# A change to a kernel

A Trainium2 kernel in raw Bass. Each change is traced through the code before it is run; then its result is given, and at the end why.

## The inputs

From the reference program:

~~~python
D_MODEL = 1024
BATCH = 1
SEQ = 1024
DEPTH = 1
N_MIXERS = 4
EPS = 1e-6
LN_EPS = 1e-5
CHUNK = 128
D_FF = 4 * D_MODEL
GM_WIDTH = 2 * D_MODEL
GM_GROUPS = 8
GM_GDIM = GM_WIDTH // GM_GROUPS
S5_WIDTH = D_MODEL
S5_GROUP = 16
S5_GROUPS = S5_WIDTH // S5_GROUP
S5_STATE = 64
S5_DT_MIN = 1e-3
S5_DT_MAX = 1e-1
RET_HEADS = max(4, D_MODEL // 256)
RET_DK = D_MODEL // RET_HEADS
RET_DV = 2 * RET_DK
RET_QD = RET_HEADS * RET_DK
RET_VD = RET_HEADS * RET_DV
ROPE_BASE = 10000.0
SC_WIDTH = D_MODEL
CONV_WIDTH = 3
kernel_name = "interleaved_hybrid_gmlp_s5_retnet_shortconv"
~~~

The reference program's inputs, by name, type and shape:

~~~text
x: float32 [1, 1024, 1024]
norm1_g: float32 [1, 1024]
norm2_g: float32 [1, 1024]
mlp_w1: float32 [1, 1024, 4096]
mlp_w2: float32 [1, 4096, 1024]
final_g: float32 [1024]
a_w_in: float32 [1, 1024, 4096]
a_ln_g: float32 [1, 2048]
a_ws: float32 [1, 8, 128, 128]
a_bs: float32 [1, 8, 128]
a_w_out: float32 [1, 2048, 1024]
b_w_in: float32 [0, 1024, 1024]
b_log_dt: float32 [0, 64]
b_a_re: float32 [0, 64, 64]
b_a_im: float32 [0, 64, 64]
b_b_re: float32 [0, 64, 64, 16]
b_b_im: float32 [0, 64, 64, 16]
b_c_re: float32 [0, 64, 16, 64]
b_c_im: float32 [0, 64, 16, 64]
b_d: float32 [0, 1024]
b_w_glu: float32 [0, 1024, 2048]
c_w_in: float32 [0, 1024, 6144]
c_gn_g: float32 [0, 2048]
c_w_out: float32 [0, 2048, 1024]
d_w_in: float32 [0, 1024, 3072]
d_conv_w: float32 [0, 3, 1, 1024]
d_w_out: float32 [0, 1024, 1024]
~~~

## The kernel

This version passes the check below. Parts that the changes do not touch are left out, as marked.

~~~python
from contextlib import ExitStack
import concourse.bass as bass
from concourse import mybir
F32 = mybir.dt.float32
F32R = mybir.dt.float32r
ALU = mybir.AluOpType
ACT = mybir.ActivationFunctionType
P = 128
T = 1024
D = 1024
W = 2 * D
F = 4 * D
GROUPS = 8
NB = 512
MT = T // P
KT = D // P
JT = W // P
BANKS = 8
QT = NB // P
WARM_UP = 4
EPS = 1e-6
LN_EPS = 1e-5
SINGLES = 8
DOUBLES = 3
SUMMED = [2, 3, 4, 5, 6, 7]
S_SINGLE = ["a11", "a12", "s2", "s1", "s3", "s4", "a22"]
S_DOUBLE = ["a11", "s1", "s2", "s4", "s3", "a12", "a22"]
COMBOS = ["a12", "s2", "s1", "s3", "s4", "a22"]
REGIONS = ["a11", "a12", "a22", "s2", "s3", "s4", "s1"]
OUT_ORDER = [0, 1, 2, 4, 3, 5, 6, 7]
READY = [(0, 1), (2, 4), (3, 5, 6), (7,)]
BLOCKS = ["c11", "c22", "c12", "c21"]
CHAIN_START = {0, 1, 3}
CHAIN_START_DOUBLE = {0, 1, 5}
def kind(n):
    return "v" if n < 2 else "u" if n < 4 else "hid"
def slot(n, pos):
    return 7 * n + pos + (7 if n >= 4 else 0)
def slot_double(d, pos):
    return 28 + pos if d == 0 else 63 + 7 * (d - 1) + pos
def unit(n, pos, k):
    return 4 * (7 * n + pos) + k + (56 if n >= 4 else 0)
def unit_double(d, pos, k):
    return (112 if d == 0 else 280 + 56 * (d - 1)) + 8 * pos + k
def done(u):
    return u + 2
def t_sum(n, i):
    return 4 * n + i + 1 + (8 if n >= 4 else 0)
def t_sum_double(d, i):
    return (16 if d == 0 else 40 + 8 * (d - 1)) + i + 1
def acted_count(n, blk, m):
    i = BLOCKS.index(blk)
    return (12 * n if n < 4 else 48 + 16 * (n - 4)) + 4 * i + m + 1
def relu_count(n, blk, m):
    return 12 * (n - 4) + 4 * BLOCKS.index(blk) + m + 1
def block_piece(n, blk, m):
    return 16 * n + 4 * BLOCKS.index(blk) + m + 1
def norm_count(n, blk, m):
    return 16 * (n - 2) + 4 * ["c11", "c12", "c22", "c21"].index(blk) + m + 1
def s_sum(n, i):
    return 4 * SUMMED.index(n) + i + 1
def stored(s, n):
    return 16 * (SUMMED.index(n) + (0 if s in ("s1", "s2") and n > 3 else 1))
def places(n):
    odd = n in (1, 3, 4, 6)
    return {"b11": 2 if odd else 0, "b21": 3 if odd else 1, "b12": 0 if odd else 2, "b22": 1 if odd else 3}
def trunk(nc, x, norm1_g, norm2_g, mlp_w1, mlp_w2, final_g, a_w_in, a_ln_g, a_ws, a_bs, a_w_out, out):
# ... lines 68 to 74 left out
    with ExitStack() as ctx:
        def at(name, shape, offset, dt=F32):
            return nc.alloc_sbuf_tensor_at(name, shape, dt, offset=offset)
        def sem(name):
            return ctx.enter_context(nc.semaphore(name))
        BASE = 4224
        REGION = 16384
        HALF = 8192
# ... lines 83 to 87 left out
        def region(name):
            return BASE + REGION * REGIONS.index(name)
# ... lines 90 to 103 left out
        def view(offset, blocks):
            first = (offset - BASE) // 2048
            return memory[:, first:first + blocks, :]
# ... lines 107 to 128 left out
        def tiny(name, shape):
            size = 4
            for s in shape[1:]:
                size *= s
            t = at(name, shape, tiny_at[0])
            tiny_at[0] += (size + 31) // 32 * 32
            return t
# ... lines 136 to 158 left out
        ps = ctx.enter_context(nc.psum_tensor("banks", [P, BANKS, NB], F32))
        sums_dram = nc.dram_tensor("sums", [len(SUMMED), 7, P, QT * NB], F32).ap()
        v_dram = nc.dram_tensor("v_blocks", [2, 4, P, QT * NB], F32).ap()
        y_dram = nc.dram_tensor("y_blocks", [4, P, QT * NB], F32).ap()
        def sums_of(n, s):
            return sums_dram[SUMMED.index(n), REGIONS.index(s)].rearrange("p (k s) -> p k s", s=NB)
        def v_of(n, blk):
            return v_dram[n, BLOCKS.index(blk)].rearrange("p (k s) -> p k s", s=NB)
        def y_of(blk):
            return y_dram[BLOCKS.index(blk)].rearrange("p (k s) -> p k s", s=NB)
# ... lines 169 to 176 left out
        def weight_double(d, h, b):
            kb, fb = int(b[1]) - 1, int(b[2]) - 1
            source, first = (w_out_v, 8 * h) if d == 0 else (w2_v, 16 * (d - 1) + 8 * h)
            return source[:, first + 4 * kb:first + 4 * kb + 4, NB * fb:NB * (fb + 1)]
        def summed_of(d, h):
            return (2, 4, 6)[d] + h
# ... lines 183 to 211 left out
        s_summed = sem("s_summed")
# ... lines 213 to 236 left out
        def set_of(s):
            return range(4 * (s % 2), 4 * (s % 2) + 4)
        def chain_set(n):
            return set_of(slot(n, 0))
        def other_set(n):
            return set_of(slot(n, 1))
        def left_buffer(d, half):
            turn = half + (14 if d == 2 else 0)
            return turn % 3
        def left_index(d, half):
            b = left_buffer(d, half)
            if b == 2:
                return (region("a22") - BASE) // 2048
            return (q_at - BASE) // 2048 + 4 * ((0 if d == 0 else 2) + b)
        def right_index(pos):
            place = {0: "s2", 1: "s2", 2: "s1", 3: "s4", 4: "s3", 5: "s2", 6: "s1"}[pos]
            return (region(place) - BASE) // 2048
        def left_first(d, pos, k):
            return left_buffer(d, 2 * pos + k // 4) == 2
        def pair_of(d, pos, k):
            i = left_index(d, 2 * pos + k // 4) + k % 4
            j = right_index(pos) + k
            i, j = min(i, j), max(i, j)
            return memory[:, i:j + 1:j - i, :]
        Y_FINAL = {"c12": 3, "c22": 4, "c11": 5, "c21": 6}
        def filled(eng, what, bank):
            eng.wait_ge(full[bank], fill[what, bank] + 1)
        def emptied(eng, what, bank):
            eng.wait_ge(drained[bank], fill[what, bank] + 1)
        def y_final(eng, blk):
            for bank in set_of(slot_double(0, Y_FINAL[blk])):
                emptied(eng, ("double", 0, Y_FINAL[blk]), bank)
        def combo_high_count(n, s):
            return (10 if n == 4 else 0) + 4 + COMBOS.index(s) + 1
        def combo_low_count(n, s):
            return (10 if n == 4 else 0) + 4 + COMBOS.index(s) + 1
        block = ctx.enter_context(nc.Block())
        @block.tensor
        def _(pe):
            def begin_fill(what, bank):
                fill[what, bank] = fills[bank]
                if fills[bank]:
                    pe.wait_ge(drained[bank], fills[bank])
                fills[bank] += 1
            def products(bank, stat_high, stat_low, mov_high, mov_low, start, stop, begins):
# ... lines 282 to 285 left out
                nc.tensor.matmul(ps[:, bank, :], stat_high, mov_low, start=False, stop=False, skip_group_check=True)
                last = nc.tensor.matmul(ps[:, bank, :], stat_low, mov_high, start=False, stop=stop,
                                        skip_group_check=True)
                if stop:
                    last.then_inc(full[bank], 1)
            def single_unit(n, pos, k):
                s = S_SINGLE[pos]
# ... lines 293 to 310 left out
                        products(bank, ring_high[e][:, c], ring_low[e][:, c], high[s][:, k, :], low[s][:, k, :],
                                 start, stop, m == 0)
            def double_unit(d, pos, k):
                pe.wait_ge(low_done, unit_double(d, pos, k) + 1)
                e = (k + 2) % 4
                left, right = (0, 1) if left_first(d, pos, k) else (1, 0)
                for m in range(4):
                    bank = set_of(slot_double(d, pos))[m]
                    if k == 0:
                        begin_fill(("double", d, pos), bank)
                    c = slice(m * P, (m + 1) * P)
                    products(bank, pair_high[e][:, left, c], pair_low[e][:, left, c],
                             pair_high[e][:, right, :], pair_low[e][:, right, :],
                             k == 0 and pos in CHAIN_START_DOUBLE, k == 7, m == 0)
            def last_units():
                for m in range(4):
                    bank = set_of(slot_double(2, 6))[m]
                    c = slice(m * P, (m + 1) * P)
                    for k in range(4, 8):
                        if m == 0:
                            pe.wait_ge(low_done, unit_double(2, 6, k) + 1)
                        e = (k + 2) % 4
                        left, right = (0, 1) if left_first(2, 6, k) else (1, 0)
                        products(bank, pair_high[e][:, left, c], pair_low[e][:, left, c],
                                 pair_high[e][:, right, :], pair_low[e][:, right, :], False, k == 7, m == 0)
            def mini(n, blk):
                held = rows[:, 4:8, 0:NB] if blk == "c12" else spare
                banks = chain_set(n) if blk == "c21" else other_set(n)
                fb = int(blk[2]) - 1
                pe.wait_ge(normed, norm_count(n, blk, 3))
                for m in range(4):
                    begin_fill(("mini", n, blk), banks[m])
                    g = 4 * (n - 2) + 2 * fb + m // 2
                    for c in range(4):
                        mm = nc.tensor.matmul(ps[:, banks[m], c * P:(c + 1) * P], held[:, c, m * P:(m + 1) * P],
                                              ws_t[:, g, :], start=True, stop=True)
                    mm.then_inc(full[banks[m]], 1)
            def warm(count):
                for _ in range(count):
                    nc.tensor.matmul(ps[:, 0, 0:P], ident[:, :], ident[:, :], start=True, stop=True)
            def first_turn():
                for k in range(4):
                    begin_fill(("turn", 0, "a11"), 4 + k)
                for c in range(4):
                    pe.wait_ge(x_scaled, c + 1)
                    for k in range(4):
                        tr = nc.tensor.transpose(ps[:, 4 + k, c * P:(c + 1) * P], rows[:, c, k * P:(k + 1) * P],
                                                 ident[:, :])
                        if c == 3:
                            tr.then_inc(full[4 + k], 1)
                    warm(3 if c < 3 else 5)
            def turn(n, blk, banks):
                tb, kb = int(blk[1]) - 1, int(blk[2]) - 1
                if n == 0:
                    pe.wait_ge(x_scaled if kb == 0 else x_scaled_b, 4 * tb + 4)
                else:
                    kb = 1 - kb
                    name = f"c{tb + 1}{kb + 1}"
                    y_final(pe, name)
                for k in range(4):
                    begin_fill(("turn", n, blk), banks[k])
                    f = (4 * kb + k) * P
                    for c in range(4):
                        tr = nc.tensor.transpose(ps[:, banks[k], c * P:(c + 1) * P],
                                                 rows[:, 4 * tb + c, f:f + P], ident[:, :])
                    tr.then_inc(full[banks[k]], 1)
            def single(n):
                for pos in range(7):
                    if pos == 3 and n == 1:
                        pe.wait_ge(ws_masked, 1)
                        for i in range(2):
                            bank = other_set(1)[2 + i]
                            begin_fill("ws", bank)
                            for c in range(4):
                                tr = nc.tensor.transpose(ps[:, bank, c * P:(c + 1) * P], ws_nat[:, 4 * i + c, :],
                                                         ident[:, :])
                            tr.then_inc(full[bank], 1)
                    for k in range(4):
                        single_unit(n, pos, k)
                        if n == 0 and pos == 0 and k > 0:
                            turn(0, {1: "a12", 2: "a21", 3: "a22"}[k], set_of(1))
                        if n == 4 and pos == 0 and k == 1:
                            turn(4, "a22", set_of(slot(4, 1)))
                        if pos == 4 and k == 1 and kind(n) == "u":
                            if n == 2:
                                for bank in other_set(1)[2:4]:
                                    emptied(pe, "ws", bank)
                            mini(n, "c11")
                        if pos == 0 and k == 2 and n == 3:
                            mini(2, "c21")
                        if pos == 6 and k == 1 and kind(n) == "u":
                            mini(n, "c22")
                if kind(n) == "u":
                    mini(n, "c12")
            def double(d):
                for pos in range(7):
                    if d == 0 and pos == 5:
                        turn(4, "a11", set_of(slot_double(0, 5)))
                    for k in range(4 if (d, pos) == (2, 6) else 8):
                        double_unit(d, pos, k)
                        if d == 0 and pos == 0 and k == 2:
                            mini(3, "c21")
                        if d == 0 and pos == 6 and k == 2:
                            turn(4, "a21", set_of(slot_double(0, 5)))
                        if d == 0 and pos == 6 and k == 5:
                            turn(4, "a12", set_of(slot_double(0, 5)))
            pe.wait_ge(ident_done, 1)
            warm(3 * WARM_UP)
            pe.wait_ge(gains_landed, 48)
            n_gains = 2 * KT + JT
            begin_fill("gains", 7)
            nc.tensor.transpose(ps[:, 7, 0:n_gains], gain_rows[:, :], ident[0:n_gains, 0:n_gains])\
              .then_inc(full[7], 1)
            warm(3)
            first_turn()
            for n in range(4):
                single(n)
            double(0)
            for n in range(4, 8):
                single(n)
            double(1)
            double(2)
            last_units()
        @block.sync
        def _(sp):
            counts = {}
            def load(key, dst, src, signal, name):
                counts[name] = counts.get(name, 0) + 16
                landed[key] = (signal, counts[name])
                sp.dma_start(dst, src).then_inc(signal, 16)
            def load_weight(n, b):
                i = places(n)["b11" if b == "b21 again" else b]
                load((b, n), quarter[i][:, :, :], weight(n, b[0:3]), quarter_landed[i], f"quarter{i}")
            pair_place = {"b11": pair_b11, "b12": pair_b12, "b22": pair_b22, "b21": pair_b11}
            pair_sem = {"b11": "b11", "b12": "b12", "b22": "b22", "b21": "b11"}
            def load_pair(d, b):
                for h in range(2):
                    load((b, d, h), pair_place[b][:, 4 * h:4 * h + 4, :], weight_double(d, h, b),
                         pair_landed[pair_sem[b], h], f"pair_{pair_sem[b]}_{h}")
            def load_left(d, half):
                pos, h = half // 2, half % 2
                n = summed_of(d, h)
                s = S_DOUBLE[pos]
                b = left_buffer(d, half)
                dst = left3 if b == 2 else quarter[(0 if d == 0 else 2) + b]
                signal = left3_landed if b == 2 else quarter_landed[(0 if d == 0 else 2) + b]
                name = "left3" if b == 2 else f"quarter{(0 if d == 0 else 2) + b}"
                sp.wait_ge(sum_stored[s], stored(s, n))
                load(("left", d, half), dst[:, :, :], sums_of(n, s), signal, name)
            def left_freed(d, half):
                if half >= 3:
                    old = half - 3
                    sp.wait_ge(low_done, unit_double(d, old // 2, 4 * (old % 2) + 3) + 1)
                elif d == 2:
                    old = half + 11
                    sp.wait_ge(low_done, unit_double(1, old // 2, 4 * (old % 2) + 3) + 1)
                elif half == 2:
                    n = 3 if d == 0 else 7
                    filled(sp, ("product", n, 6), set_of(slot(n, 6))[3])
                else:
                    n = 3 if d == 0 else 7
                    sp.wait_ge(low_done, unit(n, 4 + half, 3) + 1)
            def store_sum(n, s, src):
                sp.dma_start(sums_of(n, s), src).then_inc(sum_stored[s], 16)
            def block_ready(n, blk):
                if kind(n) == "u":
                    sp.wait_ge(gated, block_piece(n - 2, blk, 3))
                elif kind(n) == "v" and blk == "c21":
                    for bank in chain_set(n):
                        emptied(sp, ("product", n, 6), bank)
                else:
                    sp.wait_ge(acted, acted_count(n, blk, 3))
            def store_block(n, blk):
                block_ready(n, blk)
                if kind(n) == "v":
                    sp.dma_start(v_of(n, blk), block_of[blk]).then_inc(v_stored[blk], 16)
                else:
                    store_sum(n, {"c11": "a11", "c22": "a22", "c12": "a12"}[blk], block_of[blk])
            def store_s(n, i):
                s, src = [("s3", spare[:, :, :]), ("s1", block_of["c21"]), ("s2", block_of["c22"]),
                          ("s4", block_of["c12"])][i]
                sp.wait_ge(s_summed, s_sum(n, i))
                store_sum(n, s, src)
            def load_v(n, blk):
                held = n - 2
                sp.wait_ge(v_stored[blk], 16 * (held + 1))
                if blk == "c12":
                    load(("v", n, blk), block_of["c21"], v_of(held, blk), v12_landed, "v12")
                else:
                    load(("v", n, blk), spare[:, :, :], v_of(held, blk), spare_landed, "spare")
            def previous_rest(n):
                if n >= 0 and kind(n) == "u":
                    store_block(n, "c22")
                    store_block(n, "c12")
                if n >= 0 and kind(n) == "v":
                    store_block(n, "c21")
            def single(n):
                prev = n - 1 if n != 4 else -1
                previous_rest(prev)
                if prev in SUMMED:
                    store_s(prev, 0)
                if prev in SUMMED:
                    store_s(prev, 1)
                    store_s(prev, 2)
                if kind(n) == "u":
                    if prev in SUMMED:
                        sp.wait_ge(sum_stored["s3"], 16 * (SUMMED.index(prev) + 1))
                    load_v(n, "c11")
                if prev in SUMMED:
                    store_s(prev, 3)
                if kind(n) == "u":
                    if prev in SUMMED:
                        sp.wait_ge(sum_stored["s1"], stored("s1", prev))
                    else:
                        sp.wait_ge(v_stored["c21"], 16 * (prev + 1))
                        sp.wait_ge(ln_counted, block_piece(prev, "c21", 3))
                    load_v(n, "c12")
                sp.wait_ge(low_done, unit(n, 3, 3) + 1)
                load_weight(n, "b21 again")
                if n in (3, 7):
                    filled(sp, ("product", n, 2), set_of(slot(n, 2))[3])
                    load_pair(0 if n == 3 else 1, "b11")
                if kind(n) == "v" or kind(n) == "hid":
                    store_block(n, "c11")
                if kind(n) == "u":
                    for bank in other_set(n):
                        filled(sp, ("mini", n, "c11"), bank)
                    load_v(n, "c22")
                    store_block(n, "c11")
                if n not in (3, 7):
                    sp.wait_ge(low_done, unit(n, 4, 3) + 1)
                    load_weight(n + 1, "b11")
                    sp.wait_ge(t_summed, t_sum(n, 3))
                    load_weight(n + 1, "b12")
                    sp.wait_ge(low_done, unit(n, 5, 3) + 1)
                    load_weight(n + 1, "b21")
                else:
                    d = 0 if n == 3 else 1
                    left_freed(d, 0)
                    load_left(d, 0)
                    filled(sp, ("product", n, 4), set_of(slot(n, 4))[3])
                    load_pair(d, "b12")
                    left_freed(d, 1)
                    load_left(d, 1)
                if kind(n) != "u":
                    store_block(n, "c22")
                if n not in (3, 7):
                    sp.wait_ge(low_done, unit(n, 6, 3) + 1)
                    load_weight(n + 1, "b22")
                else:
                    filled(sp, ("product", n, 5), set_of(slot(n, 5))[3])
                    load_pair(d, "b22")
                if kind(n) != "u":
                    store_block(n, "c12")
                if kind(n) == "u":
                    for bank in other_set(n):
                        filled(sp, ("mini", n, "c22"), bank)
                    load_v(n, "c21")
            def load_rows(d, blk):
                load(("rows", d, blk), block_of[blk],
                     {"c11": x_v[:, 0:4, 0:NB], "c12": x_v[:, 0:4, NB:], "c21": x_v[:, 4:8, 0:NB],
                      "c22": x_v[:, 4:8, NB:]}[blk] if d == 0 else y_of(blk), rows_landed[blk], f"rows_{blk}")
            def double(d):
                def left(half):
                    left_freed(d, half)
                    load_left(d, half)
                if d < 2:
                    n = 3 if d == 0 else 7
                    last = 16 * (SUMMED.index(n) + 1)
                    previous_rest(n)
                    left(2)
                    store_s(n, 0)
                    sp.wait_ge(sum_stored["a11"], last)
                    if d == 1:
                        sp.wait_ge(y_stored["c11"], 16)
                    load_rows(d, "c11")
                    if d == 1:
                        store_s(n, 1)
                        left(3)
                    left(4)
                    if d == 1:
                        left(5)
                        store_s(n, 2)
                        store_s(n, 3)
                        left(6)
                    for blk, s in (("c22", "s2"), ("c21", "s1"), ("c12", "s4")):
                        if d == 0 and blk == "c12":
                            store_s(n, 3)
                        if d == 0 and blk != "c12":
                            sp.wait_ge(s_summed, s_sum(n, 2))
                        else:
                            sp.wait_ge(sum_stored[s], stored(s, n))
                        if d == 1:
                            sp.wait_ge(y_stored[blk], 16)
                        load_rows(d, blk)
                else:
                    left(2)
                    left(3)
                    left(4)
                    left(5)
                if d == 0:
                    for bank in chain_set(3):
                        filled(sp, ("mini", 3, "c21"), bank)
                    sp.dma_start(final_b[:, :], final_g.rearrange("(a d) -> a d", a=1).to_broadcast([P, D]))\
                      .then_inc(final_landed, 16)
                sp.wait_ge(low_done, unit_double(d, 1, 7) + 1)
                sp.wait_ge(t_summed, t_sum_double(d, 3))
                load_pair(d, "b21")
                if d != 1:
                    left(6)
                if d == 0:
                    sp.wait_ge(t_summed, t_sum(3, 3))
                    load_weight(4, "b11")
                    sp.wait_ge(low_done, unit(3, 6, 3) + 1)
                    load_weight(4, "b21")
                for half in (7, 8):
                    left(half)
                if d == 1:
                    sp.wait_ge(low_done, unit_double(1, 3, 7) + 1)
                    sp.wait_ge(t_summed, t_sum_double(1, 5))
                    load_pair(2, "b22")
                for half in (9, 10):
                    left(half)
                if d == 1:
                    sp.wait_ge(low_done, unit_double(1, 4, 7) + 1)
                    load_pair(2, "b12")
                if d == 0:
                    y_final(sp, "c12")
                    sp.dma_start(y_of("c12"), block_of["c12"]).then_inc(y_stored["c12"], 16)
                for half in (11, 12):
                    left(half)
                if d == 1:
                    sp.wait_ge(low_done, unit_double(1, 5, 7) + 1)
                    load_pair(2, "b11")
                    left_freed(2, 0)
                    load_left(2, 0)
                left(13)
                if d == 1:
                    left_freed(2, 1)
                    load_left(2, 1)
                if d == 0:
                    y_final(sp, "c22")
                    sp.dma_start(y_of("c22"), block_of["c22"]).then_inc(y_stored["c22"], 16)
                    y_final(sp, "c11")
                    sp.dma_start(y_of("c11"), block_of["c11"]).then_inc(y_stored["c11"], 16)
                    sp.wait_ge(low_done, unit_double(0, 6, 3) + 1)
                    load_weight(4, "b12")
                    sp.wait_ge(low_done, unit_double(0, 6, 7) + 1)
                    load_weight(4, "b22")
                    y_final(sp, "c21")
                    sp.dma_start(y_of("c21"), block_of["c21"]).then_inc(y_stored["c21"], 16)
            for m in range(4):
                sp.dma_start(rows[:, m], x_v[:, m]).then_inc(x_landed[m], 16)
            sp.dma_start(quarter[0][:, 0:1, :], weight(0, "b11")[:, 0:1, :]).then_inc(first_landed, 16)
            load(("b11", 0), quarter[0][:, 1:4, :], weight(0, "b11")[:, 1:4, :], quarter_landed[0], "quarter0")
            for m in range(4, MT):
                sp.dma_start(rows[:, m], x_v[:, m]).then_inc(x_landed[m], 16)
            load_weight(0, "b21")
            load_weight(0, "b12")
            load_weight(0, "b22")
            sp.dma_start(ws_nat[:, :, :], ws_v).then_inc(ws_landed, 16)
            sp.dma_start(bias[:, :, :].rearrange("p g t -> p (g t)"),
                         a_bs.rearrange("a g t -> a (g t)").to_broadcast([P, GROUPS * P])).then_inc(bias_landed, 16)
            for n in range(4):
                single(n)
            double(0)
            for n in range(4, 8):
                single(n)
            double(1)
            double(2)
            for i, m in enumerate(OUT_ORDER):
                sp.wait_ge(o_done, i + 1)
                sp.wait_ge(o_done_b, i + 1)
                sp.dma_start(out_v[:, m], rows[:, m]).then_inc(out_stored, 16)
            sp.wait_ge(out_stored, 16 * MT)
        @block.scalar
        def _(act):
            act.dma_start(gain_rows[0:KT, :], norm1_g.rearrange("a (k p) -> (a k) p", p=P)).then_inc(gains_landed, 16)
            act.dma_start(gain_rows[KT:2 * KT, :], norm2_g.rearrange("a (k p) -> (a k) p", p=P))\
               .then_inc(gains_landed, 16)
            act.dma_start(gain_rows[2 * KT:, :], a_ln_g.rearrange("a (k p) -> (a k) p", p=P)).then_inc(gains_landed, 16)
            def right_ready(n, pos):
                if pos in (0, 1, 5):
                    act.wait_ge(*landed[["b11", "b21", "", "", "", "b22"][pos], n])
                else:
                    act.wait_ge(t_summed, t_sum(n, {2: 1, 3: 0, 4: 2, 6: 3}[pos]))
            def right_place(n, pos):
                return quarter[places(n)[{0: "b11", 1: "b21", 2: "b21", 3: "b11", 4: "b12", 5: "b22", 6: "b21"}[pos]]]
            def split_high(n, pos, k):
# ... lines 700 to 717 left out
            def split_pair_high(d, pos, k):
# ... lines 719 to 723 left out
                else:
                    act.wait_ge(*landed["left", d, 2 * pos + h])
                if pos in (0, 3, 5):
                    act.wait_ge(*landed[["b11", "", "", "b22", "", "b21"][pos], d, h])
                else:
                    act.wait_ge(t_summed, t_sum_double(d, {1: 0, 2: 2, 4: 4, 6: 6}[pos] + h))
                j = 8 * pos + k
                last = 3 if d == 0 else 7
                if d < 2 and j < 2:
                    filled(act, ("product", last, 1), set_of(slot(last, 1))[3])
                elif d < 2 and j == 2:
                    act.wait_ge(unit_begun, done(u - 5))
                elif d < 2 and j == 3:
                    filled(act, ("product", last, 6), set_of(slot(last, 6))[3])
                elif k != 3:
                    act.wait_ge(unit_begun, done(u - 4))
# ... lines 740 to 744 left out
            def next_high(n, k):
                if n in (3, 7):
                    split_pair_high(0 if n == 3 else 1, 0, k)
                else:
                    split_high(n, 7, k)
# ... lines 750 to 760 left out
            def first_high(k):
                filled(act, ("turn", 0, "a11"), 4 + k)
                nc.scalar.activation(high["a11"][:, k, :], ps[:, 4 + k, :], ACT.Copy, scale=g1[:, k:k + 1])\
                  .then_inc(combo_high, 1)
            def high_a11(n, banks):
                for k in range(4):
                    emptied(act, ("turn", n, "a11"), banks[k])
                    nc.scalar.activation(high["a11"][:, k, :], raw_a11[:, k, :], ACT.Copy).then_inc(combo_high, 1)
# ... lines 769 to 962 left out
            def square_x(m):
                act.wait_ge(x_landed[m], 16)
                nc.scalar.activation((junk_a if m < 4 else junk_b)[:, m % 4, :], rows[:, m, :], ACT.Square,
                                     accum_out=x_sq[:, m:m + 1]).then_inc(x_squared, 1)
            def root_x(m):
                act.wait_ge(x_squared, m + 1)
                nc.scalar.activation(x_rms[:, m:m + 1], x_sq[:, m:m + 1], ACT.Sqrt, bias=eps[:, :], scale=1.0 / D)\
                  .then_inc(x_rooted, 1)
# ... lines 971 to 993 left out
            def finish_b(m):
                act.wait_ge(o_multiplied, m + 1)
                act.wait_ge(o_step, 3 if m < 4 else m)
                nc.scalar.activation(rows[:, m, NB:], rows[:, m, NB:], ACT.Copy, scale=o_rstd[:, m:m + 1])\
                  .then_inc(o_done_b, 1)
# ... lines 999 to 1008 left out
        def _(dve):
            def scale_x(m):
                c = slice(m, m + 1)
                dve.wait_ge(x_rooted, m + 1)
                nc.vector.reciprocal(x_rstd[:, c], x_rms[:, c]).then_inc(x_inverted, 1)
                dve.wait_ge(x_inverted, m + 1)
                nc.vector.tensor_scalar(rows[:, m, 0:NB], rows[:, m, 0:NB], x_rstd[:, c], None, ALU.mult)\
                  .then_inc(x_scaled, 1)
            def right_place(n, pos):
                return quarter[places(n)[{0: "b11", 1: "b21", 2: "b21", 3: "b11", 4: "b12", 5: "b22", 6: "b21"}[pos]]]
            def split_low(n, pos, k):
                if pos == 7:
                    n, pos = n + 1, 0
                dve.wait_ge(high_done, unit(n, pos, k) + 1)
                nc.vector.tensor_tensor(ring_low[k][:, :], right_place(n, pos)[:, k, :],
                                        ring_high[k][:, :].bitcast(F32), ALU.subtract).then_inc(low_done, 1)
            def split_pair_low(d, pos, k):
                if pos == 7:
                    d, pos = d + 1, 0
                e = (k + 2) % 4
                dve.wait_ge(high_done, unit_double(d, pos, k) + 1)
                nc.vector.tensor_tensor(pair_low[e][:, :, :], pair_of(d, pos, k), pair_high[e][:, :, :].bitcast(F32),
                                        ALU.subtract).then_inc(low_done, 1)
            def next_low(n, k):
                if n in (3, 7):
                    split_pair_low(0 if n == 3 else 1, 0, k)
                else:
                    split_low(n, 7, k)
# ... lines 1037 to 1055 left out
            def sum_t_double(d, i, h):
                c = slice(4 * h, 4 * h + 4)
                if i == 0:
                    dve.wait_ge(*landed["b11", d, h])
                    dve.wait_ge(*landed["b12", d, h])
                    dve.wait_ge(low_done, unit_double(d, 0, 4 * h + 3) + 1)
                    args = pair_b11[:, c], pair_b12[:, c], pair_b11[:, c]
                elif i == 1:
                    dve.wait_ge(*landed["b22", d, h])
                    dve.wait_ge(t_summed, t_sum_double(d, h))
                    args = pair_t2[:, c], pair_b22[:, c], pair_b11[:, c]
                elif i == 2:
                    dve.wait_ge(t_summed, t_sum_double(d, h))
                    args = pair_b12[:, c], pair_b22[:, c], pair_b12[:, c]
                else:
                    dve.wait_ge(*landed["b21", d, h])
                    dve.wait_ge(low_done, unit_double(d, 2, 4 * h + 3) + 1)
                    args = pair_t2[:, c], pair_b11[:, c], pair_t2[:, c]
                nc.vector.tensor_tensor(*args, ALU.subtract).then_inc(t_summed, 1)
            def first_low(k):
                dve.wait_ge(combo_high, k + 1)
                nc.vector.scalar_tensor_tensor(out=low["a11"][:, k, :], in0=ps[:, 4 + k, :], scalar=g1[:, k:k + 1],
                                               in1=high["a11"][:, k, :].bitcast(F32), op0=ALU.mult, op1=ALU.subtract)\
                  .then_inc(combo_low, 1)
            def evict_turned(blk, k):
                dst, f = (raw_a11, k) if blk == "a11" else (raw_a12, 4 + k)
                filled(dve, ("turn", 0, blk), 4 + k)
                if blk == "a11":
                    dve.wait_ge(combo_low, k + 1)
                nc.vector.tensor_scalar(dst[:, k, :], ps[:, 4 + k, :], g1[:, f:f + 1], None, ALU.mult)\
                  .then_inc(drained[4 + k], 1)
            def low_a11(n, k):
                dve.wait_ge(combo_high, (10 if n == 4 else 0) + k + 1)
                nc.vector.tensor_tensor(low["a11"][:, k, :], raw_a11[:, k, :], high["a11"][:, k, :].bitcast(F32),
                                        ALU.subtract).then_inc(combo_low, 1)
            def low_combo(n, s):
                dve.wait_ge(combo_high, combo_high_count(n, s))
                nc.vector.tensor_tensor(low[s][:, :, :], raw_of[s][:, :, :], high[s][:, :, :].bitcast(F32),
                                        ALU.subtract).then_inc(combo_low, 1)
# ... lines 1095 to 1126 left out
            ADD_TO = ["c11", "c22", "c12", "c12", "c22", "c11", "c21"]
            def add_rows(d, pos, steps=range(4)):
                blk = ADD_TO[pos]
                tb = int(blk[1]) - 1
                before = {3: (d, 2), 4: (d, 1), 5: (d, 0)}.get(pos)
                if before is None and d < 2:
                    dve.wait_ge(*landed["rows", d, blk])
                elif before is None:
                    before = d - 1, Y_FINAL[blk]
                for m in steps:
                    bank = set_of(slot_double(d, pos))[m]
                    filled(dve, ("double", d, pos), bank)
                    if before:
                        emptied(dve, ("double", *before), set_of(slot_double(*before))[m])
                    piece = block_of[blk][:, m, :]
                    if d == 0:
                        nc.vector.tensor_tensor(piece, ps[:, bank, :], piece, ALU.add).then_inc(drained[bank], 1)
                    else:
                        nc.vector.scalar_tensor_tensor(
                            out=piece, in0=ps[:, bank, :], scalar=y_r2[:, 4 * tb + m:4 * tb + m + 1], in1=piece,
                            op0=ALU.mult, op1=ALU.add).then_inc(drained[bank], 1)
# ... lines 1148 to 1180 left out
            def gate(n, blk):
                gate_sum(n, blk, 0)
                gate_sum(n, blk, 1)
                gate_product(n, blk, 0)
                gate_sum(n, blk, 2)
                gate_product(n, blk, 1)
                gate_sum(n, blk, 3)
                gate_product(n, blk, 2)
                gate_product(n, blk, 3)
            def sum_s(n, i):
                last = SUMMED.index(n)
                c = block_of
                if i == 0:
                    if kind(n) == "u":
                        dve.wait_ge(gated, block_piece(n - 2, "c21", 3))
                    else:
                        dve.wait_ge(acted, acted_count(n, "c21", 3))
                    if last:
                        dve.wait_ge(sum_stored["s3"], 16 * last)
                    args = spare[:, :, :], c["c11"], c["c21"], ALU.subtract
                elif i == 1 and n == 3:
                    dve.wait_ge(low_done, unit_double(0, 0, 3) + 1)
                    args = quarter[0][:, :, :], c["c21"], c["c22"], ALU.add
                elif i == 1:
                    args = c["c21"], c["c21"], c["c22"], ALU.add
                elif i == 2 and n == 3:
                    dve.wait_ge(low_done, unit_double(0, 1, 3) + 1)
                    dve.wait_ge(s_summed, s_sum(n, 0))
                    args = left3[:, :, :], c["c22"], spare[:, :, :], ALU.subtract
                elif i == 2:
                    dve.wait_ge(sum_stored["a22"], 16 * (last + 1))
                    dve.wait_ge(s_summed, s_sum(n, 0))
                    args = c["c22"], c["c22"], spare[:, :, :], ALU.subtract
                else:
                    dve.wait_ge(sum_stored["a12"], 16 * (last + 1))
                    dve.wait_ge(s_summed, s_sum(n, 2))
                    s2 = left3[:, :, :] if n == 3 else c["c22"]
                    args = c["c12"], c["c12"], s2, ALU.subtract
                nc.vector.tensor_tensor(*args).then_inc(s_summed, 1)
            def single(n):
# ... lines 1221 to 1246 left out
                    split_low(n, 1, 2)
                    split_low(n, 1, 3)
                sum_t(n, 1)
                split_low(n, 2, 0)
                if n in (0, 4):
                    low_combo(n, "s2")
                if summed:
                    sum_s(prev, 0)
                split_low(n, 2, 1)
                if n in (0, 4):
                    sum_combo(n, "s1")
                if summed:
                    sum_s(prev, 1)
                split_low(n, 2, 2)
                if summed:
                    sum_s(prev, 2)
                split_low(n, 2, 3)
                if n in (1, 2):
                    count_v(prev, "c21")
                if n == 2:
                    dve.wait_ge(ln_counted, 32)
                    for m in range(MT):
                        nc.vector.bn_aggr(ln_mv[:, m, :], ln_stats[:, m, :, :].rearrange("p a b -> p (a b)"))\
                          .then_inc(ln_step, 1)
                    dve.wait_ge(ln_step, MT)
                    nc.vector.tensor_scalar(ln_ve[:, :], ln_mv[:, :, 1], LN_EPS, None, ALU.add).then_inc(ln_step, 1)
                    dve.wait_ge(ln_rooted, 1)
                    nc.vector.reciprocal(ln_rstd[:, :], ln_std[:, :]).then_inc(ln_step, 1)
                    dve.wait_ge(ln_step, MT + 2)
                    nc.vector.scalar_tensor_tensor(out=ln_shift[:, :], in0=ln_mv[:, :, 0], scalar=-1.0,
                                                   in1=ln_rstd[:, :], op0=ALU.mult, op1=ALU.mult).then_inc(ln_step, 1)
                add_block(n, "c11")
                split_low(n, 3, 0)
                if n in (0, 4):
                    low_combo(n, "s1")
                split_low(n, 3, 1)
                if summed:
                    sum_s(prev, 3)
                split_low(n, 3, 2)
                sum_t(n, 2)
                split_low(n, 3, 3)
                if n == 1:
                    for i in range(2):
                        bank = other_set(1)[2 + i]
                        filled(dve, "ws", bank)
                        nc.vector.tensor_copy(ws_t[:, 4 * i:4 * i + 4, :],
                                              ps[:, bank, :].rearrange("p (g s) -> p g s", s=P))\
                          .then_inc(drained[bank], 1)
                if n == 2:
                    dve.wait_ge(bias_landed, 16)
                split_low(n, 4, 0)
                split_low(n, 4, 1)
                if n in (0, 4):
                    low_combo(n, "s3")
                    sum_combo(n, "s4")
                if n < 2:
                    count_v(n, "c11")
                split_low(n, 4, 2)
                split_low(n, 4, 3)
                split_low(n, 5, 0)
                split_low(n, 5, 1)
                if n in (0, 4):
                    low_combo(n, "s4")
                if kind(n) == "u":
                    gate(n, "c11")
                sum_t(n, 3)
                split_low(n, 5, 2)
                if kind(n) == "u":
                    for kept in (2, 3):
                        for bank in set_of(slot(n, kept)):
                            emptied(dve, ("product", n, kept), bank)
                    nc.vector.tensor_tensor(block_of["c12"], block_of["c12"], block_of["c22"], ALU.add)\
                      .then_inc(p5_added, 1)
                split_low(n, 5, 3)
                add_block(n, "c22")
                split_low(n, 6, 0)
                if n in (0, 4):
                    low_combo(n, "a22")
                split_low(n, 6, 1)
                split_low(n, 6, 2)
                split_low(n, 6, 3)
                add_block(n, "c12")
                next_low(n, 0)
                if n < 2:
                    count_v(n, "c22")
                next_low(n, 1)
                if kind(n) == "u":
                    gate(n, "c22")
                next_low(n, 2)
                if kind(n) == "u":
                    gate(n, "c12")
                next_low(n, 3)
                if n < 2:
                    count_v(n, "c12")
            def double(d):
                last = {0: 3, 1: 7}.get(d)
                if d == 0:
                    sum_t_double(d, 0, 0)
                    split_pair_low(d, 0, 4)
                    split_pair_low(d, 0, 5)
                    gate(3, "c21")
                    split_pair_low(d, 0, 6)
                    split_pair_low(d, 0, 7)
                    sum_t_double(d, 0, 1)
                    split_pair_low(d, 1, 0)
                    sum_s(3, 0)
                    sum_s(3, 1)
                    split_pair_low(d, 1, 1)
                    split_pair_low(d, 1, 2)
                    split_pair_low(d, 1, 3)
                elif d == 1:
                    sum_t_double(d, 0, 0)
                    split_pair_low(d, 0, 4)
                    sum_s(7, 0)
                    split_pair_low(d, 0, 5)
                    sum_s(7, 1)
                    split_pair_low(d, 0, 6)
                    split_pair_low(d, 0, 7)
                    sum_t_double(d, 0, 1)
                    for k in range(4):
                        split_pair_low(d, 1, k)
                else:
                    add_rows(1, 6)
                    sum_t_double(d, 0, 0)
                    for k in range(4, 8):
                        split_pair_low(d, 0, k)
                    sum_t_double(d, 0, 1)
                    for k in range(4):
                        split_pair_low(d, 1, k)
                for pos in range(1, 7):
                    if d == 1 and pos == 1:
                        dve.wait_ge(y_squared, 16)
                        nc.vector.tensor_scalar(y_ms_a[:, :], y_sq[:, 1, :], 1.0 / D, EPS, ALU.mult, ALU.add)\
                          .then_inc(y_step, 1)
                        dve.wait_ge(y_step, 1)
                        nc.vector.scalar_tensor_tensor(out=y_ms[:, :], in0=y_sq[:, 0, :], scalar=1.0 / D,
                                                       in1=y_ms_a[:, :], op0=ALU.mult, op1=ALU.add).then_inc(y_step, 1)
                        dve.wait_ge(y_step, 2)
                        nc.vector.reciprocal(y_r2[:, :], y_ms[:, :]).then_inc(y_step, 1)
                        dve.wait_ge(y_step, 3)
                    add_rows(d, pos - 1)
                    for k in range(4, 8):
                        split_pair_low(d, pos, k)
                        if k < 6 and pos in (1, 2, 4):
                            sum_t_double(d, {1: 1, 2: 2, 4: 3}[pos], k - 4)
                        if pos == 1 and (d, k) in ((0, 4), (1, 6)):
                            sum_s(last, 2)
                        if pos == 1 and d < 2 and k == 7:
                            sum_s(last, 3)
                        if d == 0 and pos == 5:
                            low_a11(4, k - 4)
                        if d == 2 and pos == 6 and k == 5:
                            dve.wait_ge(o_squared, 8)
                            nc.vector.tensor_scalar(o_ms_a[:, :], o_sq[:, 1, :], 1.0 / D, EPS, ALU.mult, ALU.add)\
                              .then_inc(o_step, 1)
                            dve.wait_ge(final_landed, 16)
                    if pos == 6 and d == 0:
                        sum_combo(4, "s3")
                    for k in range(4):
                        if pos < 6 or d == 1:
                            split_pair_low(d, pos + 1, k)
                        elif d == 0:
                            split_low(3, 7, k)
            def finish_first():
                dve.wait_ge(o_squared, 12)
                dve.wait_ge(o_step, 1)
                nc.vector.scalar_tensor_tensor(out=o_ms[:, :], in0=o_sq[:, 0, 0:4], scalar=1.0 / D,
                                               in1=o_ms_a[:, 0:4], op0=ALU.mult, op1=ALU.add).then_inc(o_step, 1)
                add_rows(2, 6, [0])
                dve.wait_ge(o_rooted, 1)
                nc.vector.reciprocal(o_rstd[:, 0:4], o_rms[:, 0:4]).then_inc(o_step, 1)
                dve.wait_ge(o_step, 3)
            def finish_a(m):
                nc.vector.scalar_tensor_tensor(out=rows[:, m, 0:NB], in0=rows[:, m, 0:NB], scalar=o_rstd[:, m:m + 1],
                                               in1=final_b[:, 0:NB], op0=ALU.mult, op1=ALU.mult).then_inc(o_done, 1)
            scale_x(0)
            filled(dve, "gains", 7)
            nc.vector.tensor_copy(gains[:, :], ps[:, 7, 0:2 * KT + JT]).then_inc(drained[7], 1)
            for m in range(1, 4):
                scale_x(m)
            emptied(dve, "gains", 7)
            split_low(0, 0, 0)
            first_low(0)
            first_low(1)
            evict_turned("a11", 0)
            split_low(0, 0, 1)
            first_low(2)
            evict_turned("a11", 1)
            evict_turned("a11", 2)
            first_low(3)
            evict_turned("a11", 3)
            split_low(0, 0, 2)
            scale_x(4)
            scale_x(5)
            evict_turned("a12", 0)
            evict_turned("a12", 1)
            scale_x(6)
            scale_x(7)
            split_low(0, 0, 3)
            for n in range(4):
                single(n)
            double(0)
            for n in range(4, 8):
                single(n)
            double(1)
            double(2)
            finish_first()
            for i, m in enumerate((4, 5, 6, 7)):
                for ready in READY[i][0:2] if i < 3 else ():
                    finish_a(ready)
                dve.wait_ge(o_rooted, m - 2)
                nc.vector.reciprocal(o_rstd[:, m:m + 1], o_rms[:, m:m + 1]).then_inc(o_step, 1)
                if i < 3:
                    add_rows(2, 6, [i + 1])
                dve.wait_ge(o_step, m)
                if i > 1:
                    finish_a(m)
        @block.gpsimd
        def _(pool):
            def scale_x_b(m):
                pool.wait_ge(x_inverted, m + 1)
                nc.gpsimd.tensor_scalar(rows[:, m, NB:], rows[:, m, NB:], x_rstd[:, m:m + 1], None, ALU.mult)\
                  .then_inc(x_scaled_b, 1)
            nc.gpsimd.memset(ident[:, :], 0.0).then_inc(ident_zero, 1)
            pool.wait_ge(ident_zero, 1)
            nc.gpsimd.affine_select(out=ident[:, :], in_=ident[:, :], compare_op=ALU.not_equal, fill=1.0,
                                    base=0, pattern=[[-1, P]], channel_multiplier=1).then_inc(ident_done, 1)
            nc.gpsimd.memset(eps[:, :], EPS).then_inc(eps_set, 1)
            for m in range(MT):
                scale_x_b(m)
            pool.wait_ge(ws_landed, 16)
            nc.gpsimd.affine_select(out=ws_nat[:, :, :], in_=ws_nat[:, :, :], compare_op=ALU.is_ge, fill=0.0, base=0,
                                    pattern=[[0, GROUPS], [-1, P]], channel_multiplier=1).then_inc(ws_masked, 1)
            pool.wait_ge(final_landed, 16)
            for m in range(MT):
                pool.wait_ge(o_squared, m + 1)
                nc.gpsimd.tensor_tensor(rows[:, m, NB:], rows[:, m, NB:], final_b[:, NB:], ALU.mult)\
                  .then_inc(o_multiplied, 1)
_INS = ["x", "norm1_g", "norm2_g", "mlp_w1", "mlp_w2", "final_g", "a_w_in", "a_ln_g", "a_ws", "a_bs", "a_w_out"]
def kernel(**inputs):
    import numpy as _np
    import concourse.bacc as _bacc
    from concourse import mybir as _mybir
    from concourse.bass_utils import run_bass_kernel_spmd as _run
    nc = _bacc.Bacc("TRN2", target_bir_lowering=False, num_devices=1, dynamic_dma_scratch_size=4096)
    arrays, args = {}, []
    for name in _INS:
        a = _np.ascontiguousarray(inputs[name])
        arrays[f"in_{name}_dram"] = a
        args.append(nc.dram_tensor(f"in_{name}_dram", a.shape, _mybir.dt.from_np(a.dtype), kind="ExternalInput").ap())
    args.append(nc.dram_tensor("out_0_dram", (1, T, D), F32, kind="ExternalOutput").ap())
# ... lines 1498 to 1501 left out
~~~

## The check

Each version is built for the chip and then run in the instruction-level simulator with its race detector on. The run must end, and the outputs must be finite and agree with the reference within bounds. A version can fail by a data race, a semaphore race, a deadlock, NaN or inf, wrong values, a read of memory that it has not written, or a refusal by the build. The simulator fills memory that was never written with NaN and refuses most reads of bytes that still belong to an earlier tile.

## Change 1, to the kernel above

~~~diff
--- before.py
+++ after.py
@@ -408,7 +408,7 @@
                         turn(4, "a11", set_of(slot_double(0, 5)))
                     for k in range(4 if (d, pos) == (2, 6) else 8):
                         double_unit(d, pos, k)
-                        if d == 0 and pos == 0 and k == 2:
+                        if d == 0 and pos == 0 and k == 3:
                             mini(3, "c21")
                         if d == 0 and pos == 6 and k == 2:
                             turn(4, "a21", set_of(slot_double(0, 5)))
@@ -589,13 +589,14 @@
                         left(3)
                     left(4)
                     if d == 1:
+                        store_s(n, 2)
                         left(5)
-                        store_s(n, 2)
                         store_s(n, 3)
-                        left(6)
                     for blk, s in (("c22", "s2"), ("c21", "s1"), ("c12", "s4")):
                         if d == 0 and blk == "c12":
                             store_s(n, 3)
+                        if d == 1 and blk == "c12":
+                            left(6)
                         if d == 0 and blk != "c12":
                             sp.wait_ge(s_summed, s_sum(n, 2))
                         else:
@@ -1344,8 +1345,8 @@
                     sum_t_double(d, 0, 0)
                     split_pair_low(d, 0, 4)
                     split_pair_low(d, 0, 5)
+                    split_pair_low(d, 0, 6)
                     gate(3, "c21")
-                    split_pair_low(d, 0, 6)
                     split_pair_low(d, 0, 7)
                     sum_t_double(d, 0, 1)
                     split_pair_low(d, 1, 0)
@@ -1363,8 +1364,12 @@
                     split_pair_low(d, 0, 6)
                     split_pair_low(d, 0, 7)
                     sum_t_double(d, 0, 1)
-                    for k in range(4):
-                        split_pair_low(d, 1, k)
+                    split_pair_low(d, 1, 0)
+                    split_pair_low(d, 1, 1)
+                    sum_s(7, 2)
+                    split_pair_low(d, 1, 2)
+                    split_pair_low(d, 1, 3)
+                    sum_s(7, 3)
                 else:
                     add_rows(1, 6)
                     sum_t_double(d, 0, 0)
@@ -1389,10 +1394,10 @@
                         split_pair_low(d, pos, k)
                         if k < 6 and pos in (1, 2, 4):
                             sum_t_double(d, {1: 1, 2: 2, 4: 3}[pos], k - 4)
-                        if pos == 1 and (d, k) in ((0, 4), (1, 6)):
-                            sum_s(last, 2)
-                        if pos == 1 and d < 2 and k == 7:
-                            sum_s(last, 3)
+                        if pos == 1 and (d, k) == (0, 4):
+                            sum_s(3, 2)
+                        if pos == 1 and (d, k) == (0, 7):
+                            sum_s(3, 3)
                         if d == 0 and pos == 5:
                             low_a11(4, k - 4)
                         if d == 2 and pos == 6 and k == 5:
~~~

### Trace

**1. The diff by hunk.**
- Tensor `double`: `mini(3, "c21")` moves from after unit (0,0,2) to after (0,0,3). It touches `chain_set(3)`, `spare`, `normed`, `full`.
- Sync `double(1)`: `store_s(7,2)` moves before `left(5)`, and `left(6)` moves to just before the rows load of c12. It touches blocks c22 and c12, `left3`, a quarter, `s_summed`, `sum_stored`.
- Vector `double(0)`: `gate(3,"c21")` moves after `split_pair_low(0,0,6)`.
- Vector `double(1)` preamble: `sum_s(7,2)` goes after split (1,1,1), and `sum_s(7,3)` after split (1,1,3).
- Vector position loop: the d=1 instances of those two sums are removed. For d=0 they stay at k=4 and k=7 of position 1, with `last` = 3 written out.

**2. Banks of the moved mini.** `slot(3,0)` = 21, odd, so `chain_set(3)` is banks 4 to 7. `slot_double(0,0)` = 28 gives banks 0 to 3, and `slot_double(0,1)` = 29 gives banks 4 to 7. The mini lies between two units that write only banks 0 to 3, so no `start=True` of the mini reaches an open accumulation group: the Trainium skill (the PSUM page) confines that clear to one bank and the written quadrants. On banks 4 to 7 the fill order stays product (3,6), mini, double (0,1). The counts in `fills` and `fill` are therefore unchanged. No difference here.

**3. Can the new tensor and vector order form a cycle?** The vector order is now split 4, split 5, split 6, gate, split 7. Split 6 waits `high_done, unit_double(0,0,6)+1`. The activation split has `act.wait_ge(unit_begun, done(u - 4))`, with `done(u)` = u + 2. Unit (0,0,6) is 118, so the wait is for 116, which by the counting of `done` means that unit 115, (0,0,3), has begun (the increment itself is in `products`, partly left out). Unit 3 needs only `low_done` for itself, from `next_low(3,3)`, before `double(0)`. In the new order no mini stands in front of unit 3. Split 6 therefore does not need the gate.

The gate needs `full` from the mini. The mini needs `normed`, and follows unit 3. `normalise` is left out, but in the passing order unit 3 stood behind the mini, so high split 6 already required the mini and `normed`; the normalising cannot depend on high split 6. Split 7 needs unit 3 done, that is unit 4 begun, and unit 4 needs split 4, which precedes the gate. No cycle appears in the printed lines.

**4. Does split 6 overwrite a live ring entry?** e = (6+2)%4 = 0, last used by unit 2. The wait above puts unit 3's beginning first, and the skill's TensorE page states that matmuls start and complete in program order, so unit 2 has finished reading. Moving the mini past unit 3 does not weaken this. Closed by `done(u - 4)`.

**5. Who else uses `spare` or the drained banks?** The mini for c21 reads `spare`. The next writer is `sum_s(3,0)`, whose line `dve.wait_ge(gated, block_piece(n - 2, "c21", 3))` follows the gate, which consumes the mini. Unit (0,1,0) refills banks 4 to 7 after `pe.wait_ge(drained[bank], ...)`, and its low split still follows the gate. The load of `final_b` still waits `filled(sp, ("mini", 3, "c21"), bank)`. `gate_sum` and `gate_product` are left out; the gate's internal order is unaltered.

**6. `sum_s(7,2)` early.** It writes c22 = c22 − spare. Its waits are `sum_stored["a22"]` ≥ 16·6 = 96 and `s_summed` ≥ 4·5+1 = 21. The a22 store for n = 7 is issued in sync `single(7)` by `store_block(n, "c22")`, before `double(1)`, on `acted`. That store's read of c22 is thus complete. The other reader, `sum_s(7,1)`, comes before split (1,0,6) on the vector queue, and split (1,1,1) waits, through the activation split's `done(u - 4)`, for the beginning of unit (1,0,6), which needs that low split; the sums keep the order 0, 1, 2, 3, so `s_summed` values 21 to 24 keep their meaning. Could an activation still be writing c22? `sum_s(7,0)` waits `acted_count(7,"c21",3)`, the last block in `BLOCKS`, so all four blocks are done.

**7. `sum_s(7,3)` early.** It waits `sum_stored["a12"]` ≥ 96, from `store_block(7,"c12")` at the end of sync `single(7)`, and `s_summed` ≥ 23, which is `sum_s(7,2)`. That semaphore wait is one of the cures that the skill's VectorE page names for a same-engine read after a write. It reads c12 and c22 and writes c12. Neither block has been reloaded yet: the rows load of c22 comes after `store_s(7,3)`, which waits `s_summed` ≥ 24. So the load cannot pass the sum's read of c22.

**8. Sync walk in `double(1)`.**
- `store_s(7,1)` waits 22, given by the sum after split (1,0,5).
- `left(3)`: `low_done` of (1,0,3).
- `left(4)`: of (1,0,7).
- `store_s(7,2)` waits 23, which needs splits (1,1,0) and (1,1,1). Those need left half 2, already issued, and `t_sum_double(1,0)` from `sum_t_double(1,0,0)`. No later load is required.
- `left(5)` waits (1,1,3), after `sum_s(7,2)` and not dependent on its store.
- `store_s(7,3)` waits 24, next on the vector queue.
- c22: `sum_stored["s2"]` ≥ 16·5 = 80. The n = 3 value is kept on chip, so five stores are right.
- c21: s1 ≥ 80, stored earlier.
- `left(6)`: old = 3, `low_done` of (1,1,7).
- c12: s4 ≥ 96.

**9. Does delaying `left(6)` behind the c22 and c21 loads block anything?** (1,1,7) needs `add_rows(1,0)`, with c11 rows loaded early, then half 3 (loaded) and `sum_t_double(1,1,·)`, whose b22 pair was loaded in `single(7)`. Half 6 is first needed by split (1,3,0), at the end of the pos = 2 trip. `add_rows(1,1)` needs c22 rows, now issued before `left(6)`. c12 rows are first needed in `add_rows(1,2)`, on the pos = 3 trip, well past (1,1,7). Everything moves forward.

**10. Buffers and counts of the lefts.** `left_buffer(1,3)` = 0, `(1,4)` = 1, `(1,5)` = 2, `(1,6)` = 0. Per buffer the order is unchanged, so the `landed` values hold. Could the s2 wait in `left(5)`, `stored("s2",5)` = 48, now be met by another store? The n = 7 store is issued just before it and takes the count to 80. c22 passes through a rewrite and a sum between stores; the hidden `add_block` and activation lines carry the wait for reuse. An s2 wait below the total is already made after a later store: `left(4)` needs 32 while n = 6 has been stored. The old `left(6)` likewise waited for s4 at 48 after `store_s(7,3)`. The pattern is not new.

**11. Removed loop sums.** `(d, k) == (0, 4)` and `(0, 7)` reproduce the old d = 0 places, `last` being 3. For d = 1 each sum still occurs exactly once, and none occurs for d = 2. The `s_summed` total is 24.

**12. Weighing.** The riskiest access is the rows load of c22 against `sum_s(7,3)`, closed by `store_s(7,3)` waiting on `s_summed` before the loop. Next is the gate behind split 6, closed by unit 3 no longer standing behind the mini. The remaining doubt is the hidden activation order around `normalise` and the hidden reuse waits. The forecast is that the version passes.

Verdict before the run: it passes the check (chance of passing: 88 in 100).

### Result

The version passed the check.

## Why change 1 passed

A near version failed with a data race:

~~~text
RaceCondition: Single-core race (core 0)
WRITE(rows_74) without proper synchronization with prior op READ(rows_74) which is DVE instruction #655, but this WRITE is only synchronized with DVE instructions through #643. The current op is SDMA packets on HWDGE queue of SP (qSPDynamicHW) engines 0,1,2,3,4,5,6,7,8,9,10,11,12,13,14,15 (#148 on engine 0).
Prior Instruction I-10240 : DVE TensorTensor wait:S[s_summed]>=23 out=[dt.float32@rows_74_set+512:[[8192, 128], [1024, 4], [1, 512]]] in=[dt.float32@rows_74_set+512:[[8192, 128], [1024, 4], [1, 512]], dt.float32@rows_74_set+4608:[[8192, 128], [1024, 4], [1, 512]]] op=AluOpType.subtract  update:S[s_summed]++1
[cut]
~~~

From that version to this one:

~~~diff
--- before.py
+++ after.py
@@ -592,6 +592,7 @@
                         store_s(n, 2)
                         left(5)
+                        store_s(n, 3)
                     for blk, s in (("c22", "s2"), ("c21", "s1"), ("c12", "s4")):
-                        if blk == "c12":
+                        if d == 0 and blk == "c12":
                             store_s(n, 3)
                         if d == 1 and blk == "c12":
@@ -1369,4 +1370,5 @@
                     split_pair_low(d, 1, 2)
                     split_pair_low(d, 1, 3)
+                    sum_s(7, 3)
                 else:
                     add_rows(1, 6)
@@ -1395,6 +1397,6 @@
                         if pos == 1 and (d, k) == (0, 4):
                             sum_s(3, 2)
-                        if pos == 1 and (d, k) in ((0, 7), (1, 5)):
-                            sum_s(last, 3)
+                        if pos == 1 and (d, k) == (0, 7):
+                            sum_s(3, 3)
                         if d == 0 and pos == 5:
                             low_a11(4, k - 4)
~~~

The easiest place to break was the d = 1 reload of c22. `sum_s(7,3)` computes `c["c12"], c["c12"], s2, ALU.subtract`, with s2 = `c["c22"]`, so it reads c22 after `store_s(7,2)` has become possible. The reload's own waits, `sum_stored["s2"]` ≥ 80 and `y_stored["c22"]` ≥ 16, do not cover that read. What covers it is `store_s(n, 3)` placed before the `for blk` loop. It makes sync wait `s_summed` ≥ 24, the increment of `sum_s(7,3)`, before issuing any of the three loads in that loop.

The near version left `store_s` in the loop under `blk == "c12"`, after the c22 and c21 loads, and ran the sum at (1, 5). Its message names a DVE subtract waiting `s_summed` ≥ 23, updating that semaphore, with inputs at offsets 512 and 4608 of `rows_74`, and a sync-queue DMA write ordered only through DVE #643, not #655. The write's destination is cut off, but the printed lines leave only the c22 rows load: 4608 is c22's start, and no other load that sync issues in `double(1)` before it waits for 24 writes bytes that the sum reads. By the code, #643, twelve vector instructions before the sum, is split (1,1,3), the one that `left(5)` waits for.

The rule, a DMA's write needs a wait that covers another engine's earlier read of the same bytes, comes from the message. In this version that wait also closes no cycle: `sum_s(7,3)` stands in the preamble, after split (1,1,3), needing only loads and stores already issued.

The trace in hindsight. The forecast was right. Step 7 decided it: the c22 load follows `store_s(7,3)`, "which waits `s_summed` ≥ 24"; step 12 names that same pair as the riskiest, and the near version's race confirms it. Steps 3, 5 and 10 leaned in part on left-out `products`, `normalise`, the gate helpers and `add_block`. The pass settles those doubts for the simulator's run; it settles nothing about the chip (not run).

To carry over. When a store that carries a completion wait is moved around buffer reloads, list every reader of each reloaded buffer, second operands and stores included, and check that the waits before the reload cover every one of them.
